# A change to a kernel

A Trainium2 kernel in raw Bass. Each change is traced through the code before it is run; then its result is given, and at the end why.

## The inputs

From the reference program:

~~~python
D_MODEL = 1024
BATCH = 1
SEQ = 1024
DEPTH = 2
DEC_BATCH = 1
DEC_SEQ = 32
PAST_LEN = 512
CHUNK = 64
N_EVEN = (DEPTH + 1) // 2
N_ODD = DEPTH // 2
SSM_WIDTH = D_MODEL // 2
SSM_GROUP = 16
SSM_GROUPS = SSM_WIDTH // SSM_GROUP
SSM_STATE = 64
DT_MIN = 1e-3
DT_MAX = 1e-1
HEAD_DIM = 64
N_HEADS = (D_MODEL // 2) // HEAD_DIM
N_KV_HEADS = 2
GQ = N_HEADS // N_KV_HEADS
WINDOW = 128
WINDOW_CHUNKS = WINDOW // CHUNK
ROPE_THETA = 10000.0
EVEN_IN = SSM_WIDTH + (N_HEADS + 2 * N_KV_HEADS) * HEAD_DIM
CONV_WIDTH = 3
N_MEM = 256
X_HEADS = 4
X_HEAD_DIM = D_MODEL // X_HEADS
D_FF = 2816
EPS = 1e-6
NEG = -1e30
kernel_name = 'hybrid_s5_swa_shortconv_stream_step'
F32 = jnp.float32
~~~

The reference program's inputs, by name, type and shape:

~~~text
x_prompt: float32 [1, 1024, 1024]
x_sample: float32 [1, 32, 1024]
mem_prompt: float32 [1, 256, 1024]
cache_win_k: float32 [1, 1, 128, 2, 64]
cache_win_v: float32 [1, 1, 128, 2, 64]
state_ssm_re: float32 [1, 1, 32, 64]
state_ssm_im: float32 [1, 1, 32, 64]
state_conv_mix: float32 [1, 1, 2, 1024]
state_conv_ffn: float32 [2, 1, 2, 2816]
cache_mem_k: float32 [2, 1, 256, 4, 256]
cache_mem_v: float32 [2, 1, 256, 4, 256]
norm_mix: float32 [2, 1024]
norm_xattn: float32 [2, 1024]
norm_ffn: float32 [2, 1024]
norm_final: float32 [1024]
w_in_even: float32 [1, 1024, 1280]
w_out_even: float32 [1, 1024, 1024]
ssm_a_re: float32 [1, 32, 64]
ssm_a_im: float32 [1, 32, 64]
ssm_log_dt: float32 [1, 32, 64]
ssm_b_re: float32 [1, 32, 64, 16]
ssm_b_im: float32 [1, 32, 64, 16]
ssm_c_re: float32 [1, 32, 16, 64]
ssm_c_im: float32 [1, 32, 16, 64]
ssm_d: float32 [1, 32, 16]
w_glu: float32 [1, 512, 512]
attn_sinks: float32 [1, 8]
w_in_odd: float32 [1, 1024, 3072]
conv_mix_w: float32 [1, 3, 1024]
w_out_odd: float32 [1, 1024, 1024]
xattn_wq: float32 [2, 1024, 1024]
xattn_wkv: float32 [2, 1024, 2048]
xattn_wo: float32 [2, 1024, 1024]
ffn_w_up: float32 [2, 1024, 5632]
ffn_conv_w: float32 [2, 3, 2816]
ffn_w_down: float32 [2, 2816, 1024]
~~~

## The kernel

This version passes the check below. Parts that the changes do not touch are left out, as marked.

~~~python
from contextlib import ExitStack
import numpy as np
import concourse.bass as bass
from concourse import mybir
F32, F32R, I32 = mybir.dt.float32, mybir.dt.float32r, mybir.dt.int32
ALU = mybir.AluOpType
ACT = mybir.ActivationFunctionType
AX = mybir.AxisListType
P = 128
D, KT = 1024, 8
SEQ, DEC = 1024, 32
NCH, CW = 3, 354
TW = NCH * CW
S0 = TW - DEC
# ... lines 15 to 17 left out
CK, NCK = 8, SEQ // 8
CC = NCK + 1 + DEC // CK
# ... lines 20 to 27 stand in the diff
N0, T0 = {}, {}
_n = _t = 0
for _name, _b, _tl in PHASES:
    N0[_name], T0[_name] = _n, _t
# ... lines 32 to 36 left out
for _name, _w in [("g_mix0", 8), ("g_x0", 8), ("g_f0", 8), ("g_mix1", 8), ("g_x1", 8), ("g_f1", 8), ("g_fin", 8),
                  ("cm_w", 24), ("cm_s", 16), ("cf_w0", 66), ("cf_s0", 44), ("cf_w1", 66), ("cf_s1", 44),
                  ("sink", 8), ("a_re", 16), ("a_im", 16), ("log_dt", 16), ("h0_re", 16), ("h0_im", 16)]:
# ... lines 40 to 46 stand in the diff
        self.sem, self.n = sem, len(names)
        self.k = {x: i + 1 for i, x in enumerate(names)}
    def at(self, name, i=0):
        return self.sem, i * self.n + self.k[name]
GAIN = {"inp": "g_mix0", "x0": "g_x0", "f0": "g_f0", "c1": "g_mix1", "x1": "g_x1", "f1": "g_f1", "fin": "g_fin"}
QSLOT = {"k": 0, "q0": 1, "q1": 0, "q2": 1, "q3": 0}
# ... lines 53 to 59 left out
def build(nc, a):
    with ExitStack() as ctx:
        cursor = [16512]
        def place(name, shape, dt=F32, offset=None):
            size = (4 * int(np.prod(shape[1:])) + 31) // 32 * 32
            if offset is None:
                offset = cursor[0]
                cursor[0] += size
            return nc.alloc_sbuf_tensor_at(name, shape, dt, offset=(offset + 31) // 32 * 32)
        def region(start, limit):
            start = (start + 31) // 32 * 32
            pos = [start]
            def put(name, shape, dt=F32):
                t = place(name, shape, dt, offset=pos[0])
                pos[0] += (4 * int(np.prod(shape[1:])) + 31) // 32 * 32
                assert pos[0] <= limit, (name, pos[0] - limit)
                return t
            return put
# ... lines 78 to 88 left out
        hh_off = cursor[0]
        HH = place("HH", [P, 2, TW], F32R)
        HL = place("HL", [P, 2, TW], F32R)
        hh_end = cursor[0]
        rstd_off = cursor[0]
        RSTD = place("RSTD", [P, TW])
# ... lines 95 to 101 left out
        arena, end = cursor[0], 229344
        put = region(arena, end)
# ... lines 104 to 107 left out
        WX = place("WX", [P, 2, BLK], offset=arena)
        WHX = put("WHX", [P, 2, BLK], F32R)
        WLX = [put("WLX0", [P, BLK], F32R), place("WLX1", [P, BLK], F32R, offset=rstd_off + 4 * TW)]
        XR = place("XR", [P, KT, TW], offset=x_end - 4 * KT * TW)
        put = region(16512, xh_off)
        PR, PI = put("PR", [P, 16, 8, 16]), put("PI", [P, 16, 8, 16])
# ... lines 114 to 131 stand in the diff
        put = region(16512, xh_off)
        MR2 = put("MR2", [P, KT, NMEM])
        WK = [put(f"WK{x}", [P, BLK]) for x in range(6)]
        put = region(arena, end)
        UJ = put("UJ", [P, 4, CK, CC])
        Q = put("Q", [P, 4, TW])
        KB = put("KB", [P, 1408])
        VB = put("VB", [P, 11, P])
# ... lines 140 to 144 left out
        KS = place("KS", [P, 512], offset=vtt_off)
# ... lines 146 to 148 left out
        put = region(hh_off, hh_end)
        COS, SIN = put("COS", [P, TW]), put("SIN", [P, TW])
        QR = put("QR", [P, 2, TW])
        UG = place("UG", [P, 32, CC], offset=arena)
        SB = place("SB", [P, 2, 8, 256], offset=wh_off)
        PT = place("PT", [P, 8, 2, P], offset=rstd_off)
        put = region(xh_off, x_end)
# ... lines 156 to 161 left out
        put = region(hh_off, hh_end)
        S1, S2 = put("S1", [P, 16, NCK + DEC // CK]), put("S2", [P, 16, NCK + DEC // CK])
        GY = place("GY", [P, 4, TW], offset=hh_off)
        put = region(arena + 4 * 4 * CK * CC, end)
        GH, GL = put("GH", [P, 4, TW], F32R), put("GL", [P, 4, TW], F32R)
        put = region(arena, end)
# ... lines 168 to 176 left out
        put = region(arena + (2 * 4 * TW + 31) // 32 * 32, end)
# ... lines 178 to 183 left out
        PS = ctx.enter_context(nc.psum_tensor("PS", [P, 8, 512], F32))
# ... lines 185 to 189 left out
        def kv_slot(s):
            return (WR[:, s, :], WH[:, s, :], WL[:, s, :]) if s < 2 else (WX[:, s - 2, :], WHX[:, s - 2, :], WLX[s - 2][:])
# ... lines 192 to 202 left out
        w_hi, w_lo = sem("w_hi"), sem("w_lo")
        tile_done = sem("tile_done")
        kv_copy, kv_out = sem("kv_copy"), [sem(f"kv_out{x}") for x in range(2)]
# ... lines 206 to 209 left out
        par_vec, par_pe, par_act = (sem("par_" + x) for x in ("vec", "pe", "act"))
        c_ld, b_ld, d_ld = sem("par_c_load"), sem("par_b_load"), sem("par_d_load")
        zero_out, rot_out, cm_out, tm_out = sem("zeros_out"), sem("rotations_out"), sem("cm_out"), sem("tm_out")
# ... lines 213 to 216 left out
        n_act, n_sum, n_lo, n_tot, n_rs = {}, {}, {}, {}, {}
        for q in NORMS:
            n_act[q] = Steps(sem(f"norm_{q}_act"), [s + str(m) for m in range(KT) for s in ({"inp": ["sq", "hi"], "fin": ["sq"]}.get(q, ["sq", "hi"]))])
# ... lines 220 to 223 left out
        add = {q: sem(f"add_{q}") for q in ADDS}
# ... lines 225 to 234 left out
        ivec = Steps(sem("inp_vec"), names)
        iact = Steps(sem("inp_act"), [x + s for x in INP for s in {"u": "PS", "V": "ab"}.get(x[0], "")])
        zeroed, tm_made = sem("mixer_zeroed"), sem("tm_made")
        mix_ld, uj_out, ug_in = sem("mix_loads"), sem("u_to_dram"), sem("u_by_group")
# ... lines 239 to 242 left out
        ab_act = Steps(sem("values_act"), ["PTa", "PTb", "YB"])
        ab_vec = Steps(sem("values_vec"), ["sum", "rec", "PTc", "PTd", "OS"])
        ab_pe = Steps(sem("values_pe"), ["PTa", "PTb", "PTc", "PTd", "PV", "OT"])
        ssm_ld, cm_ld = sem("ssm_loads"), sem("ssm_cm_load")
# ... lines 247 to 249 left out
        y_out, y_in, small_out = sem("y_to_dram"), sem("y_back"), sem("new_state_out")
# ... lines 251 to 265 left out
            xp[l] = Steps(sem(f"x{l}_pe"), skew([("S", 0), ("T", 2)], 11, {4: "Vs", 8: "Va"}, "Vb"))
# ... lines 267 to 282 left out
        mark = {"H": 26, "S": 30, "inp": KT - 1}
        block = ctx.enter_context(nc.Block())
        @block.vector
        def _(dv):
            def chain(s):
                count = [0]
                def do(ins):
                    count[0] += 1
                    ins.then_inc(s, 1)
                    dv.wait_ge(s, count[0])
                    return count[0]
# ... lines 294 to 298 left out
            for h in range(2):
                k = slice(4 * h, 4 * h + 4)
                dv.wait_ge(mem_hi, h + 1)
                dv.tensor_tensor(ML[:, k, :], MR[:, k, :], MH[:, k, :].bitcast(F32), ALU.subtract).then_inc(mem_lo, 1)
            def kv_low(n):
                raw, h, l = kv_slot(n % 4)
                dv.wait_ge(w_hi, n + 1)
                dv.tensor_tensor(l, raw, h.bitcast(F32), ALU.subtract).then_inc(w_lo, 1)
            step = chain(par_vec)
            low, spent = [0], [0]
# ... lines 309 to 315 stand in the diff
                return done
            for _ in range(2):
                kv_low(low[0])
                low[0] += 1
            dv.wait_ge(ld, 16)
            R = [AS[:, k, :] for k in range(17)]
# ... lines 322 to 344 left out
            def angles():
# ... lines 346 to 361 left out
                do(dv.tensor_scalar(p, z, CCOS[0], None, ALU.mult))
                for c in CCOS[1:]:
# ... lines 364 to 372 stand in the diff
                                        op0=ALU.mult, op1=ALU.subtract).then_inc(n_lo[q], 1)
            def last_adds(ph, first_tile, nxt):
                for m in range(KT + 1):
                    if m < KT:
                        dv.wait_ge(tile_done, first_tile + m)
                        dv.wait_ge(add[ph], ADDS[ph] - 2 * KT + m + 1)
# ... lines 379 to 401 stand in the diff
                return [x[:, 0:16 * w].rearrange("p (t w) -> p t w", t=16) for x in tmp]
            def first_powers():
                do(dv.memset(AR[:, :, 0], 1.0))
                do(dv.memset(AI[:, :, 0], 0.0))
                do(dv.tensor_tensor(AR[:, :, 1], rho, cs, ALU.mult))
                do(dv.tensor_tensor(AI[:, :, 1], rho, sn, ALU.mult))
                for w in (1, 2, 4):
                    cmul(AR[:, :, w + 1:2 * w + 1], AI[:, :, w + 1:2 * w + 1], AR[:, :, 1:w + 1], AI[:, :, 1:w + 1],
                         AR[:, :, w:w + 1].to_broadcast([P, 16, w]), AI[:, :, w:w + 1].to_broadcast([P, 16, w]), *temps(w), w=16 * w)
                do(dv.tensor_tensor(RHO8[:], rho, rho, ALU.mult))
                for _ in range(2):
                    do(dv.tensor_tensor(RHO8[:], RHO8[:], RHO8[:], ALU.mult))
                for i in range(3):
                    o = (ERP[:, :, 1], EIP[:, :, 1]) if i == 2 else (cs, sn)
                    cmul(*o, cs, sn, cs, sn, *R[12:16])
                do(dv.memset(ERP[:, :, 0], 1.0))
                do(dv.memset(EIP[:, :, 0], 0.0))
            def rotations(widths):
                for w in widths:
                    cmul(ERP[:, :, w + 1:2 * w + 1], EIP[:, :, w + 1:2 * w + 1], ERP[:, :, 1:w + 1], EIP[:, :, 1:w + 1],
                         ERP[:, :, w:w + 1].to_broadcast([P, 16, w]), EIP[:, :, w:w + 1].to_broadcast([P, 16, w]), *temps(w), w=16 * w)
                return step.count[0]
            def pw(x, j):
                return x[:, :, j:j + 8].unsqueeze(3).to_broadcast([P, 16, 8, 16])
            def ch(x):
                return x[:].unsqueeze(2).to_broadcast([P, 16, 8, 16])
# ... lines 428 to 439 stand in the diff
                nr, den, d2, fr, fi, q1, q2 = R[10:17]
                ai = AI[:, :, 1]
                do(dv.tensor_scalar(nr, AR[:, :, 1], -1.0, None, ALU.add))
                do(dv.tensor_tensor(den, lr, lr, ALU.mult))
                do(dv.tensor_tensor(d2, li, li, ALU.mult))
                do(dv.tensor_tensor(den, den, d2, ALU.add))
                do(dv.reciprocal(den, den))
                do(dv.tensor_tensor(q1, nr, lr, ALU.mult))
                do(dv.tensor_tensor(q2, ai, li, ALU.mult))
                do(dv.tensor_tensor(fr, q1, q2, ALU.add))
                do(dv.tensor_tensor(fr, fr, den, ALU.mult))
                do(dv.tensor_tensor(q1, ai, lr, ALU.mult))
                do(dv.tensor_tensor(q2, nr, li, ALU.mult))
                do(dv.tensor_tensor(fi, q1, q2, ALU.subtract))
                do(dv.tensor_tensor(fi, fi, den, ALU.mult))
                def b16(x):
                    return x.unsqueeze(2).to_broadcast([P, 16, 16])
                dv.wait_ge(c_ld, 32)
                do(dv.memset(CRD[:], 0.0))
                do(dv.memset(NCID[:], 0.0))
                for q in range(2):
                    r, c = slice(64 * q, 64 * q + 64), slice(16 * q, 16 * q + 16)
                    do(dv.tensor_copy(CRD[r, :, c], CR[r]))
                    do(dv.tensor_scalar(NCID[r, :, c], CI[r], -1.0, None, ALU.mult))
                dv.wait_ge(b_ld, 32)
                t = [T3[:].rearrange("p t i c -> p (t i c)")[:, 256 * k:256 * k + 256].rearrange("p (t w) -> p t w", t=16) for k in range(4)]
                cmul(BBR[:], BBI[:], b16(fr), b16(fi), BR[:], BI[:], *t)
            def powers_re():
                do(dv.tensor_tensor(PR[:], pw(AR, 0), ch(BBR), ALU.mult))
                do(dv.tensor_tensor(T3[:], pw(AI, 0), ch(BBI), ALU.mult))
                do(dv.tensor_tensor(PR[:], PR[:], T3[:], ALU.subtract))
            def powers_im():
                do(dv.tensor_tensor(PI[:], pw(AR, 0), ch(BBI), ALU.mult))
                do(dv.tensor_tensor(T3[:], pw(AI, 0), ch(BBR), ALU.mult))
                mark["P"] = do(dv.tensor_tensor(PI[:], PI[:], T3[:], ALU.add))
            def impulse_rows():
                dv.wait_ge(par_kr, 1)
# ... lines 477 to 489 stand in the diff
                    if x in ("q2", "q3"):
                        dv.wait_ge(*ivec.at({"q2": "rot_q0", "q3": "rot_q1"}[x]))
                    dv.tensor_tensor(tiled(QR[:, QSLOT[x], :]), ps, tiled(RSTD[:]), ALU.mult).then_inc(ivec.sem, 1)
                elif x == "v":
# ... lines 494 to 505 stand in the diff
                    dst = LNV[:] if y == "k" else Q[:, int(y[1]), :]
                    qr = QR[:, QSLOT[y], :]
                    dv.tensor_tensor(tiled(dst), ps, tiled(SIN[:]), ALU.mult).then_inc(ivec.sem, 1)
                    dv.wait_ge(*ivec.at(y))
                    dv.tensor_tensor(qr, qr, COS[:], ALU.mult).then_inc(ivec.sem, 1)
                    dv.wait_ge(*ivec.at("cos_" + y))
                    if y == "k":
                        dv.tensor_tensor(KB[:, P:P + SEQ], LNV[:, 0:SEQ], qr[:, 0:SEQ], ALU.add).then_inc(ivec.sem, 1)
# ... lines 514 to 538 stand in the diff
                if scores:
                    if not (isinstance(k, int) and k < 2):
                        dv.wait_ge(*ab_pe.at("PTd", k - 2))
                    for b in range(4):
                        dv.wait_ge(*aa_pe.at(f"S{b}", k))
                        dv.scalar_tensor_tensor(out=SB[0:nq, s, 2 * b:2 * b + 2, :], in0=PS[0:nq, b, :].rearrange("p (h k) -> p h k", h=2),
                                                scalar=0.125, in1=MASK[0:nq, kind, :].unsqueeze(1).to_broadcast([nq, 2, 256]),
# ... lines 546 to 556 left out
                if scores:
# ... lines 558 to 560 left out
                    dv.tensor_tensor(SMX[0:nq, s, 0:8], SMX[0:nq, s, 0:8], col("sink", 0, 8)[0:nq], ALU.max).then_inc(aa_vec.sem, 1)
                    dv.wait_ge(*aa_vec.at("maxs", k))
                    dv.tensor_scalar(SMX[0:nq, s, 8:16], SMX[0:nq, s, 0:8], -1.0, None, ALU.mult).then_inc(aa_vec.sem, 1)
                    dv.tensor_tensor(SMX[0:nq, s, 40:48], col("sink", 0, 8)[0:nq], SMX[0:nq, s, 0:8], ALU.subtract).then_inc(aa_vec.sem, 1)
                if values:
                    dv.wait_ge(*ab_pe.at("PV", j))
# ... lines 567 to 581 stand in the diff
                for lo, w, init in ((1, NCK, None), (NCK + 2, DEC // CK, ("h0_re", "h0_im"))):
                    for t in range(8 * half, 8 * half + 8):
# ... lines 584 to 590 stand in the diff
            dv.wait_ge(ssm_rot, mark["S"])
            dv.memset(GY[:, :, SEQ:S0], 0.0).then_inc(glu_vec.sem, 1)
            for j in range(4):
                dv.wait_ge(*glu_act.at(f"bh{j}"))
                dv.tensor_tensor(XL[:, j, :], Q[:, j, :], XH[:, j, :].bitcast(F32), ALU.subtract).then_inc(glu_vec.sem, 1)
# ... lines 596 to 617 left out
            def cross(l, prev, nxt):
# ... lines 619 to 629 left out
                def split(i):
# ... lines 631 to 637 left out
                def attend(i, more=True):
                    tile = i * 10 + (t0 + 3)
                    for k in range(12):
                        t = k
                        if t < 9:
                            nq = query_tile(t)[0]
# ... lines 644 to 650 left out
                        if 0 <= t < 9:
                            nq = query_tile(t)[0]
# ... lines 653 to 657 left out
                        if 0 <= t < 9:
                            nq, c0, _ = query_tile(t)
# ... lines 660 to 712 left out
            def ffn(l, nxt):
# ... lines 714 to 732 left out
                def low(g, e):
# ... lines 734 to 761 left out
            def conv(nxt):
# ... lines 763 to 792 left out
                def group(g, t):
                    def between():
                        for m in range(KT):
                            dv.wait_ge(tile_done, t + (2 + m))
                            if not isinstance(g, int):
                                dv.wait_ge(add[q], g * 8 + (m - 15))
                            dv.tensor_tensor(tiled(X[:, m, :]), tiled(X[:, m, :]), pset((1 + m) % 2), ALU.add).then_inc(add[q], 1)
# ... lines 800 to 816 left out
        def _(pe):
# ... lines 818 to 854 left out
            def impulses():
                pe.wait_ge(par_vec, mark["P"])
# ... lines 857 to 859 left out
                    mm = pe.matmul(o, PI[:, t].rearrange("p i c -> p (i c)"), NCID[:, t, :], start=False, stop=True, skip_group_check=True)
                mm.then_inc(par_kr, 1)
# ... lines 862 to 870 stand in the diff
            def quad(part, q, first=False):
                for s in range(4):
                    pe.wait_ge(w_lo, q * 4 + (s + 1))
                    _, h, l = kv_slot(s)
                    if part % 2 == 0:
                        if not (first and s < 2):
                            pe.wait_ge(kv_copy, q * 4 + (s - 1))
# ... lines 878 to 896 left out
            pe.wait_ge(kv_copy, 16)
            evac = {x: iact.at("VTb") if x == "VT" else ivec.at("sin_" + x[1:] if x[0] == "R" else x) for x in INP}
            n = N0["inp"]
            for j, x in enumerate(INP):
# ... lines 901 to 907 stand in the diff
                    for t in range(9):
                        w = P if t < 8 else DEC
                        c0 = t * P if t < 8 else S0
                        mm = pe.transpose(PS[0:w, 3 * s + t // 4, (t % 4) * P:(t % 4 + 1) * P], VTT[:, c0:c0 + w], IDENT[:])
                    mm.then_inc(tile_done, 1)
                elif x[0] == "R":
                    pe.wait_ge(*ivec.at(x[1:]))
                    if x == "Rk":
# ... lines 916 to 918 left out
                    mm.then_inc(tile_done, 1)
                else:
                    tile_a(n, n % 2, s, split="inp" if j == 0 else None, rest="inp" if j == 1 else None)
# ... lines 922 to 928 stand in the diff
                    pe.wait_ge(m2_ld, 16)
                    if p:
# ... lines 931 to 941 left out
            def att(k, s, nq=P, values=True, scores=True, vb=None, pair=None):
# ... lines 943 to 976 left out
                if pair is not None:
                    kv_pair(pair, 3)
# ... lines 979 to 982 left out
            def values(k):
                if isinstance(k, int):
# ... lines 985 to 998 stand in the diff
                    if k >= 3:
                        pe.wait_ge(ssm_copy, k - 2)
                    for q in range(2):
# ... lines 1002 to 1012 stand in the diff
            pe.wait_ge(*ab_act.at("YB", 8))
            pe.wait_ge(k2_copy, 8)
            for g in range(32):
# ... lines 1016 to 1018 left out
                o = PS[:, b, 0:CC]
# ... lines 1020 to 1024 left out
            for b in range(4):
                pe.wait_ge(*glu_vec.at(f"bl{2 * (b // 2) + 1}"))
                block_b(n + b, b % 2, [(add["out"], max(4 * b + o - 1, 1)) if 4 * b + o >= 2 else (ssm_act, 32) for o in range(4)],
                        H=XH, L=XL, k0=2 * (b // 2))
# ... lines 1029 to 1041 left out
            for b in range(4):
                pe.wait_ge(*glu_vec.at(f"lo{2 * (b // 2) + 1}"))
                block_b(n + b, b % 2, [(add["out"], 16 + 4 * b + o - 1) if 4 * b + o >= 2 else glu_act.at(f"sig{2 + o}") for o in range(4)],
                        H=XH, L=XL, k0=4 + 2 * (b // 2))
            def cross(l):
# ... lines 1047 to 1068 left out
                def attend(i, more=True):
# ... lines 1070 to 1075 left out
                    for k in range(11):
                        t = k
                        if t < 9:
                            nq, c0, st = query_tile(t)
# ... lines 1080 to 1091 left out
                        if 0 <= t < 9:
                            nq = query_tile(t)[0]
# ... lines 1094 to 1219 left out
        def _(sp):
# ... lines 1221 to 1251 left out
            stream(N0["inp"] + 2, N0["outb"] + 2)
            sp.wait_ge(tile_done, T0["outb"])
            sp.wait_ge(rot_out, 32)
            for t, nm in ((ER, "er"), (EI, "ei"), (TMR, "tm")):
                if nm == "tm":
                    sp.wait_ge(*ivec.at("rot_q3"))
                    sp.wait_ge(par_vec, mark["C"])
# ... lines 1259 to 1269 stand in the diff
                for b in range(2):
                    sp.dma_start(WK[2 * (p % 3) + b][:], a["w"][KV_LATER + 2 * p + b]).then_inc(k2_ld[p % 3], 16)
# ... lines 1272 to 1295 left out
        def _(pool):
# ... lines 1297 to 1299 left out
            def sum_squares(q, m):
# ... lines 1301 to 1304 left out
                else:
                    pool.wait_ge(n_sum[q], m)
                    pool.tensor_tensor(RSTD[:], RSTD[:], sq, ALU.add).then_inc(n_sum[q], 1)
            done = [0]
            def blocks(upto):
                lo, hi = done[0] // 2, upto // 2
                with pool.Fori(lo, hi) as i:
# ... lines 1312 to 1322 stand in the diff
                rot[0] += 1
                ins.then_inc(ssm_rot, 1)
                pool.wait_ge(ssm_rot, rot[0])
            rot = [0]
            segments = ((1, NCK, 0), (NCK + 2, DEC // CK, NCK))
# ... lines 1328 to 1355 left out
            def memory_blocks(l, n):
                def low():
# ... lines 1358 to 1383 left out
        def _(act):
            def hi_block(n, s):
                act.wait_ge(w_raw[s], (n - s) * 8 + (16 - 8 * N0["inp"]))
                act.activation(WH[:, s, :], WR[:, s, :], ACT.Copy).then_inc(w_hi, 1)
            def step(n, s, tiles):
                act.wait_ge(tile_done, tiles)
                hi_block(n + 2, s)
# ... lines 1391 to 1399 stand in the diff
                    if m >= 2:
                        act.wait_ge(n_sum[q], m - 1)
                    act.activation(SQ[:, m % 2, :], X[:, m, :], ACT.Square).then_inc(n_act[q].sem, 1)
                if q != "fin":
                    act.activation(XH[:, m, :], X[:, m, :], ACT.Copy, scale=col(GAIN[q], m)).then_inc(n_act[q].sem, 1)
# ... lines 1405 to 1414 left out
            def kv_hi(s, q):
                act.wait_ge(kv_raw[s], q * 16 + 16)
                raw, h, _ = kv_slot(s)
                act.activation(h, raw, ACT.Copy).then_inc(w_hi, 1)
            def kv_block(part, q, s):
# ... lines 1420 to 1424 left out
                if part % 2 == 0:
                    act.activation(KVS[:, part % 2, bass.ds(q * 4 + (s - 8 * part), 1), :].rearrange("p o m -> p (o m)"),
                                   PS[:, 3 * (s % 2), 0:NMEM], ACT.Copy).then_inc(kv_copy, 1)
                elif s % 2:
                    for mt in range(2):
                        act.activation(KVS[:, part % 2, bass.ds(q * 4 + (s - 1 - 8 * part), 2), mt * P:(mt + 1) * P],
                                       PS[:, VALUE_BANKS[s // 2][mt], 0:256].rearrange("p (b c) -> p b c", b=2), ACT.Copy).then_inc(kv_copy, 1)
            def input_powers():
                act.wait_ge(tile_done, T0["outb"])
# ... lines 1434 to 1440 stand in the diff
                act.dma_start(t[:], a[nm]).then_inc(c_ld, 16)
            for part in range(2):
                for q in (2 * part, 2 * part + 1):
                    for s in range(4):
                        b = 4 * q + s
                        kv_block(part, q, s)
                        if b < KT:
                            act.dma_start(XR[:, b, :], a["x"][:, b, :]).then_inc(x_ld[b], 16)
                        if b in NORM_AT:
                            m = NORM_AT.index(b)
# ... lines 1451 to 1464 stand in the diff
            act.dma_start(VB[:, 9, :], a["past_v"]).then_inc(mix_ld, 16)
            n = N0["inp"]
            for j, x in enumerate(INP):
                if x in INP_BLOCKS:
                    if n < N0["outb"] - 2:
                        step(n, n % 2, T0["inp"] + j + 1)
                    n += 1
                if j == 0:
                    rstd("inp")
                if x == "VT":
                    s = j % 2
                    act.wait_ge(tile_done, T0["inp"] + j + 1)
# ... lines 1477 to 1494 stand in the diff
                        act.dma_start(a["tm"][r:P, i, :], KR[0:P - r, :]).then_inc(tm_out, 16)
                if x[0] == "u":
                    t = int(x[1])
# ... lines 1498 to 1503 stand in the diff
                    act.dma_start(a["k_new"][:, P:P + DEC], KB[:, 1280:1312]).then_inc(small_out, 16)
                    act.dma_start(a["v_new"][:, 0:P], VTT[:, SEQ - P:SEQ]).then_inc(small_out, 16)
                    act.dma_start(a["v_new"][:, P:P + DEC], VTT[:, S0:TW]).then_inc(small_out, 16)
            def queries(k, nq=P):
                cols = slice(S0, TW) if isinstance(k, int) and k == 8 else slice(k * P, k * P + P) if isinstance(k, int) else bass.ds(k * P, P)
                return Q[:, :, cols]
            def stage(k, nq=P):
# ... lines 1511 to 1513 left out
                act.activation(QS[:, :, 0:nq], queries(k), ACT.Copy).then_inc(aq.sem, 1)
                for g in range(2):
# ... lines 1516 to 1522 stand in the diff
                        act.wait_ge(*ab_pe.at(nm, j))
                        act.activation(PT[:, 2 * b:2 * b + 2, :, 0:nj], PS[:, 4 + b, :].rearrange("p (h k q) -> p h k q", h=2, k=2)[:, :, :, 0:nj],
# ... lines 1525 to 1532 stand in the diff
                        act.activation(SB[0:nq, s, h, :], SB[0:nq, s, h, :], ACT.Exp, bias=SMX[0:nq, s, 8 + h:9 + h],
                                       accum_out=SMX[0:nq, s, 16 + h:17 + h]).then_inc(aa_act.sem, 1)
                    act.activation(SMX[0:nq, s, 24:32], SMX[0:nq, s, 40:48], ACT.Exp).then_inc(aa_act.sem, 1)
                if values:
                    act.wait_ge(*ab_pe.at("OT", j))
                    act.nop(nofuse=True)
                    act.activation(Q[:, :, S0:TW] if not scores else queries(j), PS[:, 4, :].rearrange("p (j q) -> p j q", j=4)[:, :, 0:nj],
                                   ACT.Copy).then_inc(ab_act.sem, 1)
            def kv_evac(p):
                act.wait_ge(k2_done, p + 1)
                if p:
                    act.wait_ge(k2_out, 16 * p)
                else:
                    act.wait_ge(small_out, 64)
                o = PS[:, 7, :] if p < 4 else PS[:, 7, :].rearrange("p (m b c) -> p b m c", m=2, b=2)
# ... lines 1548 to 1573 stand in the diff
            for g in range(32):
                act.wait_ge(ssm_y, 1 + g)
                act.activation(UG[:, g, :], PS[:, g % 8, 0:CC], ACT.Copy).then_inc(ssm_act, 1)
            act.wait_ge(ssm_act, 32)
            act.wait_ge(ssm_rot, mark["S"])
            for j in range(4):
                act.activation(XH[:, j, :], Q[:, j, :], ACT.Copy).then_inc(glu_act.sem, 1)
# ... lines 1581 to 1618 left out
            def cross(l, nxt):
# ... lines 1620 to 1636 left out
                def attend(i, more=True):
# ... lines 1638 to 1641 left out
                    for k in range(11):
                        t = k
                        if t < 9:
                            nq = query_tile(t)[0]
# ... lines 1646 to 1651 left out
                        if 0 <= t < 9:
                            nq, c0, _ = query_tile(t)
# ... lines 1654 to 1757 left out
def _layout(i):
# ... lines 1759 to 1765 left out
    pair = np.array([h * 64 + d for j in range(4) for h in (j, j + 4) for d in range(64)])
    we = f["w_in_even"][0]
    u, q, k, v = we[:, :512], we[:, 512:1024][:, pair], we[:, 1024:1152], we[:, 1152:1280]
    inp = {"k": kblocks(k)[0], "v": kblocks(v)[0]}
# ... lines 1770 to 1805 left out
    def put(name, x):
        c, n = COLS[name]
        cols[:, c:c + n] = x.reshape(P, n)
    for nm, key in (("mix", "norm_mix"), ("x", "norm_xattn"), ("f", "norm_ffn")):
# ... lines 1810 to 1818 left out
    for nm, key in (("a_re", "ssm_a_re"), ("a_im", "ssm_a_im"), ("log_dt", "ssm_log_dt")):
# ... lines 1820 to 1891 left out
~~~

## The check

Each version is built for the chip and then run in the instruction-level simulator with its race detector on. The run must end, and the outputs must be finite and agree with the reference within bounds. A version can fail by a data race, a semaphore race, a deadlock, NaN or inf, wrong values, a read of memory that it has not written, or a refusal by the build. The simulator fills memory that was never written with NaN and refuses most reads of bytes that still belong to an earlier tile.

## Change 1, to the kernel above

~~~diff
--- before.py
+++ after.py
@@ -20,8 +20,8 @@
 NEG = -1e30
 BLK = 1024
 VALUE_BANKS = ((4, 5), (0, 3))
-KV_DVE = 12
-NORM_AT = (5, 6, 8, 9, 10, 11, 12, 13)
+KV_PACED = 12
+NORM_AT = (2, 4, 5, 6, 7, 8, 9, 11)
 KV_LATER = 16
 PHASES = [("kv", 16, 16), ("inp", 10, 16), ("outb", 4, 16), ("glu", 2, 4), ("outa", 4, 16), ("x0", 16, 40), ("f0", 66, 132),
           ("c1", 32, 56), ("x1", 16, 40), ("f1", 66, 132)]
@@ -40,7 +40,7 @@
     COLS[_name] = (_c, _w)
     _c += _w
 NCOL = _c
-INP = ["k", "v", "Rk", "q0", "VT", "q1", "Rq0", "q2", "Rq1", "q3", "Rq2", "u0", "Rq3", "u1", "u2", "u3"]
+INP = ["u0", "u1", "u2", "u3", "k", "v", "Rk", "q0", "VT", "q1", "Rq0", "q2", "Rq1", "q3", "Rq2", "Rq3"]
 INP_BLOCKS = [x for x in INP if x[0] != "R" and x != "VT"]
 class Steps:
     def __init__(self, sem, names):
@@ -114,18 +114,18 @@
         er_off = 16512 + 2 * 4 * 16 * P
         ERP, EIP = put("ERP", [P, 16, NCK + 1]), put("EIP", [P, 16, NCK + 1])
         AI = put("AI", [P, 16, 9])
-        SQN = place("SQN", [P, 2, TW], offset=er_off)
+        SQN = place("SQN", [P, KT, TW], offset=16512)
         T1, T2 = place("T1", [P, 16, 8, 16], offset=er_off), place("T2", [P, 16, 8, 16], offset=er_off + 4 * 16 * P)
-        put = region(arena, arena + 4 * 4 * CK * CC)
+        q_off = arena + 4 * 4 * CK * CC
+        put = region(q_off, q_off + 4 * 4 * TW)
         T3 = put("T3", [P, 16, 8, 16])
         BBR, BBI = put("BBR", [P, 16, 16]), put("BBI", [P, 16, 16])
         CRD, NCID = put("CRD", [P, 16, 32]), put("NCID", [P, 16, 32])
         BR, BI = put("BR", [P, 16, 16]), put("BI", [P, 16, 16])
-        T4 = place("T4", [P, 16, 8, 16], offset=hh_off)
-        put = region(hh_off + 2 * 4 * TW, hh_end)
-        KR, DD = put("KR", [P, 512]), put("DD", [16, 512])
+        KR = place("KR", [P, 512], offset=q_off + 4 * (16 * P + 2 * 256 + 2 * 512))
         put = region(end - 4128, end)
         CR, CI = put("CR", [P, 16, 16]), put("CI", [P, 16, 16])
+        DD = place("DD", [16, 512], offset=end - 4128)
         AS = put("AS", [P, 17, 16])
         ASI = put("ASI", [P, 16], I32)
         AR = put("AR", [P, 16, 9])
@@ -309,7 +309,7 @@
             def do(ins, w=16):
                 done = step(ins)
                 spent[0] += 200 + 1.2 * w
-                if spent[0] >= 1300 and low[0] < KV_DVE:
+                if spent[0] >= 1300 and low[0] < KV_PACED:
                     kv_low(low[0])
                     low[0] += 1
                     spent[0] = 0
@@ -364,9 +364,6 @@
                     do(dv.scalar_tensor_tensor(out=p, in0=p, scalar=c, in1=z, op0=ALU.add, op1=ALU.mult))
                 do(dv.scalar_tensor_tensor(out=cs, in0=p, scalar=1.0, in1=sg, op0=ALU.add, op1=ALU.mult))
             angles()
-            while low[0] < KV_DVE:
-                kv_low(low[0])
-                low[0] += 1
             def norm_lo(q, m):
                 dv.wait_ge(*n_act[q].at(f"hi{m}"))
                 dv.scalar_tensor_tensor(out=XL[:, m, :], in0=(XR if q == "inp" else X)[:, m, :], scalar=col(GAIN[q], m), in1=XH[:, m, :].bitcast(F32),
@@ -379,23 +376,29 @@
                         dv.tensor_tensor(tiled(X[:, m, :]), tiled(X[:, m, :]), pset(m % 2), ALU.add).then_inc(add[ph], 1)
                     if m >= 1 and nxt != "fin":
                         norm_lo(nxt, m - 1)
+            split = 0
+            for n in range(low[0] - 1, N0["inp"]):
+                if n >= low[0]:
+                    kv_low(n)
+                while split < KT and NORM_AT[split] + 4 <= n:
+                    norm_lo("inp", split)
+                    split += 1
+            assert split == KT
+            low[0] = N0["inp"]
             do_sum = chain(n_sum["inp"])
-            for m in range(KT):
-                norm_lo("inp", m)
-                if m == 1:
-                    do_sum(dv.tensor_tensor(RSTD[:], SQN[:, 0, :], SQN[:, 1, :], ALU.add))
-                elif m:
-                    do_sum(dv.tensor_tensor(RSTD[:], RSTD[:], SQN[:, m % 2, :], ALU.add))
+            do_sum(dv.tensor_tensor(RSTD[:], SQN[:, 0, :], SQN[:, 1, :], ALU.add))
+            for m in range(2, KT):
+                do_sum(dv.tensor_tensor(RSTD[:], RSTD[:], SQN[:, m, :], ALU.add))
             assert mark["inp"] == do_sum.count[0]
             zero = chain(zeroed)
-            dv.wait_ge(kv_copy, 16)
-            dv.wait_ge(tile_done, N0["inp"])
-            for s in kv_out:
-                dv.wait_ge(s, 16)
-            zero(dv.memset(KB[:, 0:P], 0.0))
-            zero(dv.memset(KB[:, 1312:1408], 0.0))
-            zero(dv.memset(VB[:, 0, :], 0.0))
-            mark["Z"] = zero(dv.memset(VB[:, 10, :], 0.0))
+            def zero_pads():
+                dv.wait_ge(kv_copy, 16)
+                for s in kv_out:
+                    dv.wait_ge(s, 16)
+                zero(dv.memset(KB[:, 0:P], 0.0))
+                zero(dv.memset(KB[:, 1312:1408], 0.0))
+                zero(dv.memset(VB[:, 0, :], 0.0))
+                mark["Z"] = zero(dv.memset(VB[:, 10, :], 0.0))
             tt = [T[:].rearrange("p t i c -> p (t i c)") for T in (PR, PI)]
             tmp = [tt[0][:, 0:1024], tt[0][:, 1024:2048], tt[1][:, 0:1024], tt[1][:, 1024:2048]]
             def temps(w):
@@ -428,12 +431,12 @@
             def readout_re():
                 dv.wait_ge(rot_out, 32)
                 do(dv.tensor_tensor(T1[:], pw(AR, 1), ch(CR), ALU.mult))
-                do(dv.tensor_tensor(T4[:], pw(AI, 1), ch(CI), ALU.mult))
-                do(dv.tensor_tensor(T1[:], T1[:], T4[:], ALU.subtract))
+                do(dv.tensor_tensor(T3[:], pw(AI, 1), ch(CI), ALU.mult))
+                do(dv.tensor_tensor(T1[:], T1[:], T3[:], ALU.subtract))
             def readout_im():
                 do(dv.tensor_tensor(T2[:], pw(AI, 1), ch(CR), ALU.mult))
-                do(dv.tensor_tensor(T4[:], pw(AR, 1), ch(CI), ALU.mult))
-                do(dv.tensor_tensor(T2[:], T2[:], T4[:], ALU.add))
+                do(dv.tensor_tensor(T3[:], pw(AR, 1), ch(CI), ALU.mult))
+                do(dv.tensor_tensor(T2[:], T2[:], T3[:], ALU.add))
                 mark["C"] = do(dv.tensor_scalar(T2[:], T2[:], -1.0, None, ALU.mult))
             def input_weights():
                 lr, li = col("a_re", 0, 16), col("a_im", 0, 16)
@@ -477,13 +480,22 @@
                 do(dv.tensor_copy(KR[:], PS[:, 6, :]))
                 dv.wait_ge(d_ld, 16)
                 mark["K"] = do(dv.tensor_tensor(KR[0:16, :], KR[0:16, :], DD[:], ALU.add))
+            first_powers()
             for j, x in enumerate(INP):
                 ps = pset(j % 2)
                 if x != "VT":
                     dv.wait_ge(tile_done, T0["inp"] + j + 1)
                 if j == 0:
                     dv.wait_ge(n_rs["inp"], 6)
+                if x == "Rk":
                     dv.wait_ge(mix_ld, 96)
+                    dv.wait_ge(*iact.at("u3S"))
+                if x == "Rq3":
+                    dv.wait_ge(tm_out, 16 * CK)
+                if x == "q3":
+                    dv.wait_ge(small_out, 64)
+                    dv.wait_ge(tile_done, T0["inp"] + INP.index("VT") + 1)
+                    mark["KS"] = zero(dv.memset(KS[:], 0.0))
                 if x in ("k", "q0", "q1", "q2", "q3"):
                     if x == "q1":
                         dv.wait_ge(*ivec.at("rotS_k"))
@@ -494,12 +506,9 @@
                     dv.tensor_tensor(tiled(VTT[:]), ps, tiled(RSTD[:]), ALU.mult).then_inc(ivec.sem, 1)
                 elif x[0] == "u":
                     t = int(x[1])
-                    if t == 1:
-                        dv.wait_ge(small_out, 64)
-                        dv.wait_ge(tile_done, T0["inp"] + INP.index("VT") + 1)
-                        mark["KS"] = zero(dv.memset(KS[:], 0.0))
                     zero(dv.memset(UJ[:, t, :, NCK:NCK + 1], 0.0))
-                    dv.wait_ge(*(ivec.at("rotS_k") if t == 0 else iact.at(f"u{t - 1}S")))
+                    if t:
+                        dv.wait_ge(*iact.at(f"u{t - 1}S"))
                     dv.tensor_tensor(tiled(LNV[:]), ps, tiled(RSTD[:]), ALU.mult).then_inc(ivec.sem, 1)
                 elif x[0] == "R":
                     y = x[1:]
@@ -514,25 +523,22 @@
                         dv.tensor_tensor(KB[:, 1280:1312], LNV[:, S0:TW], qr[:, S0:TW], ALU.add).then_inc(ivec.sem, 1)
                     else:
                         dv.tensor_tensor(dst, dst, qr, ALU.add).then_inc(ivec.sem, 1)
-                if x == "k":
-                    first_powers()
-                elif x == "v":
-                    rotations((1, 2, 4, 8, 16))
+                if x == "u0":
+                    rotations((1, 2, 4, 8, 16, 32))
+                elif x == "u1":
+                    mark["E"] = rotations((64,))
+                    zero_pads()
+                elif x == "u2":
+                    input_weights()
+                elif x == "u3":
+                    powers_re()
+                elif x == "k":
+                    powers_im()
                 elif x == "Rk":
-                    rotations((32,))
+                    readout_re()
                 elif x == "q0":
-                    mark["E"] = rotations((64,))
-                elif x == "q1":
-                    input_weights()
-                elif x == "q2":
-                    powers_re()
-                elif x == "q3":
-                    powers_im()
-                elif x == "Rq3":
-                    readout_re()
-                elif x == "u1":
                     readout_im()
-                elif x == "u2":
+                elif x == "Rq0":
                     impulse_rows()
             def att(k, s, nq=P, kind=1, values=True, scores=True):
                 j, z, nj = k - 1, 1 - s, P
@@ -567,15 +573,13 @@
                     dv.wait_ge(*ab_vec.at("rec", j))
                     dv.tensor_tensor(OS[0:nj, :].rearrange("p (h d) -> p h d", h=8), PS[0:nj, 6, :].rearrange("p (h d) -> p h d", h=8),
                                      SMX[0:nj, z, 48:56].unsqueeze(2).to_broadcast([nj, 8, 64]), ALU.mult).then_inc(ab_vec.sem, 1)
-            att(0, 0, kind=0, values=False)
-            att(1, 1)
-            att(2, 0)
             dv.memset(HR[:, :, 0], 0.0).then_inc(ssm_scan, 1)
             dv.memset(HI[:, :, 0], 0.0).then_inc(ssm_scan, 1)
             for k in range(32):
                 dv.wait_ge(ssm_v, k + 1)
                 dv.tensor_copy((HR, HI)[k % 2][:, k // 2, 1:CC + 1], PS[:, 4 + k % 3, 0:CC]).then_inc(ssm_copy, 1)
-            for k in (3, 4, 5):
+            att(0, 0, kind=0, values=False)
+            for k in (1, 2, 3):
                 att(k, k % 2)
             dv.wait_ge(ssm_rot, 12)
             for half in range(2):
@@ -584,7 +588,9 @@
                         for s, h, nm in ((S1, HR, 0), (S2, HI, 1)):
                             dv.tensor_tensor_scan(h[:, t, lo:lo + w], RHO8[:, t:t + 1].to_broadcast([P, w]), s[:, t, 0 if init is None else NCK:][:, 0:w],
                                                   col(init[nm], t) if init else 0.0, ALU.mult, ALU.add).then_inc(ssm_scan, 1)
-                att(6 + half, half)
+                att(4 + half, half)
+            for k in (6, 7):
+                att(k, k % 2)
             att(8, 0, nq=DEC, kind=2)
             att(9, 1, scores=False)
             dv.wait_ge(*ab_act.at("YB", 8))
@@ -862,9 +868,9 @@
             def transposes():
                 for ri in range(2):
                     for tq in range(4):
-                        b = 4 + (4 * ri + tq) % 4
-                        if 4 * ri + tq >= 4:
-                            pe.wait_ge(par_act, 4 * ri + tq - 3)
+                        b = 6 + tq % 2
+                        if 4 * ri + tq >= 2:
+                            pe.wait_ge(par_act, 4 * ri + tq - 1)
                         for t in range(4):
                             mm = pe.transpose(PS[:, b, t * P:(t + 1) * P], (PR, PI)[ri][:, 4 * tq + t].rearrange("p i c -> p (i c)"), IDENT[:])
                         mm.then_inc(par_pe, 1)
@@ -901,7 +907,7 @@
                 s = j % 2
                 if j >= 2:
                     pe.wait_ge(*evac[INP[j - 2]])
-                if x == "u1":
+                if x == "q1":
                     impulses()
                 if x == "VT":
                     pe.wait_ge(*ivec.at("v"))
@@ -922,7 +928,6 @@
                     n += 1
                     if j == 0:
                         norm_total("inp", (0, 1))
-            pe.wait_ge(*ivec.at("u3"))
             def kv_pair(p, piece):
                 if piece == 0:
                     pe.wait_ge(k2_ld[p % 3], 32 * (p // 3) + 32)
@@ -985,14 +990,11 @@
                     return lambda kt: VB[:, k + kt, :]
                 return lambda kt: VB[:, bass.ds(k + kt, 1), :].rearrange("p o d -> p (o d)")
             pe.wait_ge(par_vec, mark["K"])
-            att(0, 0, values=False)
             transposes()
             pe.wait_ge(par_act, 8)
-            att(1, 1, vb=values(0))
-            att(2, 0, vb=values(1), pair=0)
-            pe.wait_ge(ssm_ld, 48)
             pe.wait_ge(ug_in, 128)
-            pe.wait_ge(*ab_act.at("YB", 1))
+            for x in ("sin_q2", "sin_q3"):
+                pe.wait_ge(*ivec.at(x))
             for t in range(16):
                 for ri in range(2):
                     k = 2 * t + ri
@@ -1002,11 +1004,14 @@
                         mm = pe.matmul(PS[64 * q:64 * q + 64, 4 + k % 3, 0:CC], BT[:, ri, t, 64 * q:64 * q + 64], UG[:, 2 * t + q, :],
                                        start=True, stop=True)
                     mm.then_inc(ssm_v, 1)
+            att(0, 0, values=False)
             pe.wait_ge(ssm_copy, 32)
+            for k in (1, 2):
+                att(k, k % 2, vb=values(k - 1), pair=k - 1)
             for k in range(3, 8):
-                att(k, k % 2, vb=values(k - 1), pair=k - 2)
-            att(8, 0, nq=DEC, vb=values(7), pair=6)
-            att(9, 1, scores=False, vb=values(9), pair=7)
+                att(k, k % 2, vb=values(k - 1), pair=k - 1)
+            att(8, 0, nq=DEC, vb=values(7), pair=7)
+            att(9, 1, scores=False, vb=values(9))
             pe.wait_ge(ssm_rot, mark["H"])
             pe.wait_ge(cm_ld, 32)
             pe.wait_ge(tm_made, 1)
@@ -1259,11 +1264,6 @@
                     sp.wait_ge(tm_out, 16 * CK)
                     sp.wait_ge(zero_out, 16 * 11)
                 sp.dma_start(t[:], a[nm]).then_inc(ssm_ld, 16)
-            sp.wait_ge(*iact.at("u3S"))
-            sp.dma_start(a["uj"].rearrange("(t g) c j k -> (g c) t (j k)", g=8), UJ[:].rearrange("p t j c -> p t (j c)")).then_inc(uj_out, 16)
-            sp.wait_ge(uj_out, 16)
-            for r in range(CK):
-                sp.dma_start(UG[16 * (7 - r):16 * (7 - r) + 16, :, :], a["uj"].rearrange("g c j k -> j c g k")[r]).then_inc(ug_in, 16)
             sp.wait_ge(par_act, 8)
             sp.wait_ge(cm_out, 64)
             def kv_load(p):
@@ -1312,11 +1312,7 @@
                     for s in (0, 1):
                         lo_block(i * 2 + s, s)
                 done[0] = upto
-            pool.wait_ge(w_lo, KV_DVE)
-            for n in range(KV_DVE, N0["inp"]):
-                raw, h, l = kv_slot(n % 4)
-                pool.wait_ge(w_hi, n + 1)
-                pool.tensor_tensor(l, raw, h.bitcast(F32), ALU.subtract).then_inc(w_lo, 1)
+            pool.wait_ge(w_lo, N0["inp"])
             done[0] = N0["inp"]
             blocks(N0["outb"])
             def do(ins):
@@ -1391,9 +1387,7 @@
             def norm_tile(q, m, x_final):
                 act.wait_ge(*x_final)
                 if q == "inp":
-                    if m >= 2:
-                        act.wait_ge(n_sum[q], max(1, m - 2))
-                    act.activation(SQN[:, m % 2, :], XR[:, m, :], ACT.Square).then_inc(n_act[q].sem, 1)
+                    act.activation(SQN[:, m, :], XR[:, m, :], ACT.Square).then_inc(n_act[q].sem, 1)
                     act.activation(XH[:, m, :], XR[:, m, :], ACT.Copy, scale=col(GAIN[q], m)).then_inc(n_act[q].sem, 1)
                     return
                 if q != "inp":
@@ -1434,7 +1428,7 @@
                 for k in range(8):
                     act.wait_ge(par_pe, k + 1)
                     act.activation(BT[:, k // 4, 4 * (k % 4):4 * (k % 4) + 4, :].rearrange("p t c -> p (t c)"),
-                                   PS[:, 4 + k % 4, :], ACT.Copy).then_inc(par_act, 1)
+                                   PS[:, 6 + k % 2, :], ACT.Copy).then_inc(par_act, 1)
             for s in range(4):
                 kv_hi(s, 0)
             for t, nm in ((CR, "c_re"), (CI, "c_im")):
@@ -1451,14 +1445,14 @@
                             norm_tile("inp", m, (x_ld[m], 16))
                 act.wait_ge(kv_copy, 8 * part + 8)
                 act.dma_start(a["memkv"][part], KVS[:, part % 2].rearrange("p b m -> p (b m)")).then_inc(kv_out[part], 16)
-            for t, nm in ((BR, "b_re"), (BI, "b_im")):
-                act.dma_start(t[:], a[nm]).then_inc(b_ld, 16)
             act.wait_ge(ld, 32)
             act.wait_ge(ready, 2)
             act.dma_start(COS[:], a["cos"]).then_inc(mix_ld, 16)
             act.dma_start(SIN[:], a["sin"]).then_inc(mix_ld, 16)
             for s in kv_out:
                 act.wait_ge(s, 16)
+            for t, nm in ((BR, "b_re"), (BI, "b_im")):
+                act.dma_start(t[:], a[nm]).then_inc(b_ld, 16)
             act.dma_start(ROT[:], a["rot"]).then_inc(mix_ld, 16)
             act.dma_start(MASK[:], a["mask"]).then_inc(mix_ld, 16)
             act.dma_start(KB[:, 1152:1280], a["past_k"]).then_inc(mix_ld, 16)
@@ -1477,18 +1471,21 @@
                     act.wait_ge(zeroed, mark["Z"])
                     act.activation(VB[:, 1:9, :].rearrange("p (b s) c -> p b (s c)", b=2), PS[:, 3 * s:3 * s + 2, :], ACT.Copy).then_inc(iact.sem, 1)
                     act.activation(VB[0:DEC, 10, :], PS[0:DEC, 3 * s + 2, 0:P], ACT.Copy).then_inc(iact.sem, 1)
-                if x == "q2":
+                if x == "u3":
                     act.wait_ge(par_vec, mark["E"])
                     for d, t in ((a["er"], ERP), (a["ei"], EIP)):
                         act.dma_start(d, t[:]).then_inc(rot_out, 16)
-                if x == "u1":
-                    act.wait_ge(*ivec.at("rot_q3"))
+                if x == "q0":
+                    act.wait_ge(uj_out, 16)
+                    for r in range(CK):
+                        act.dma_start(UG[16 * (7 - r):16 * (7 - r) + 16, :, :], a["uj"].rearrange("g c j k -> j c g k")[r]).then_inc(ug_in, 16)
+                if x == "q1":
+                    act.wait_ge(par_vec, mark["C"])
                     act.dma_start(DD[:], a["d_diag"]).then_inc(d_ld, 16)
-                if x == "u3":
-                    act.wait_ge(par_vec, mark["C"])
                     for ri, t in enumerate((T1, T2)):
                         for h in range(2):
                             act.dma_start(pair_rows(ri, h, h), t[64 * h:64 * h + 64].rearrange("p t j h -> p t (j h)")).then_inc(cm_out, 16)
+                if x == "q3":
                     act.wait_ge(par_vec, mark["K"])
                     for i in range(CK):
                         r = 16 * (7 - i)
@@ -1498,6 +1495,9 @@
                     act.wait_ge(*ivec.at(x))
                     act.activation(UJ[:, t, :, 0:NCK], LNV[:, 0:SEQ].rearrange("p (c j) -> p j c", j=CK), ACT.Copy).then_inc(iact.sem, 1)
                     act.activation(UJ[:, t, :, NCK + 1:CC], LNV[:, S0:TW].rearrange("p (c j) -> p j c", j=CK), ACT.Copy).then_inc(iact.sem, 1)
+                if x == "u3":
+                    act.wait_ge(*iact.at("u3S"))
+                    act.dma_start(a["uj"].rearrange("(t g) c j k -> (g c) t (j k)", g=8), UJ[:].rearrange("p t j c -> p t (j c)")).then_inc(uj_out, 16)
                 if x == "q1":
                     act.wait_ge(*ivec.at("rotS_k"))
                     act.dma_start(a["k_new"][:, 0:P], KB[:, 1024:1152]).then_inc(small_out, 16)
@@ -1516,7 +1516,7 @@
                     r = slice(64 * g, 64 * g + 64)
                     act.activation(KS[r, 256 * g:256 * g + 256], KB[r, 1152:1408] if nq < P else KB[r, k * P:k * P + 256] if isinstance(k, int)
                                    else KB[r, bass.ds(k * P, 256)], ACT.Copy).then_inc(aq.sem, 1)
-            def att(k, s, nq=P, values=True, scores=True, then=P, between=None):
+            def att(k, s, nq=P, values=True, scores=True, then=P):
                 j, z, nj = k - 1, 1 - s, P if scores else DEC
                 if values:
                     for b, nm in enumerate(("PTa", "PTb")):
@@ -1525,8 +1525,6 @@
                                        ACT.Copy).then_inc(ab_act.sem, 1)
                 if then:
                     stage(k + 1, then)
-                if between:
-                    between()
                 if scores:
                     act.wait_ge(*aa_vec.at("ds", k))
                     for h in range(8):
@@ -1548,26 +1546,25 @@
                 act.activation(KV2[:] if p < 4 else KV2[:].rearrange("p (b m c) -> p b m c", b=2, m=2), o, ACT.Copy).then_inc(k2_copy, 1)
                 act.wait_ge(k2_copy, p + 1)
                 act.dma_start(a["memkv"][2 + p // 4][:, (p % 4) * 512:(p % 4) * 512 + 512], KV2[:]).then_inc(k2_out, 16)
+            input_powers()
             act.wait_ge(*ivec.at("rot_q3"))
             act.wait_ge(*iact.at("VTb"))
             act.wait_ge(zeroed, mark["KS"])
             stage(0)
-            att(0, 0, values=False, between=input_powers)
+            att(0, 0, values=False)
             att(1, 1)
-            att(2, 0)
             kv_evac(0)
             act.wait_ge(ssm_ld, 48)
             act.activation(TM[:].rearrange("p g (j h) -> p j g h", j=CK), TMR[:].rearrange("p j (g h) -> p j g h", g=32),
                            ACT.Copy).then_inc(tm_made, 1)
-            for k in range(3, 7):
+            for k in range(2, 7):
                 att(k, k % 2)
-                kv_evac(k - 2)
+                kv_evac(k - 1)
             att(7, 1, then=DEC)
-            kv_evac(5)
+            kv_evac(6)
             att(8, 0, nq=DEC, then=0)
-            kv_evac(6)
+            kv_evac(7)
             att(9, 1, scores=False, then=0)
-            kv_evac(7)
             act.wait_ge(*ab_pe.at("PTd", 8))
             for s in (0, 1):
                 hi_block(N0["outb"] + s, s)
~~~

### Trace

1. Hunks in order.
- Constants: `KV_PACED = 12`; `NORM_AT` moves earlier, to blocks 2..11.
- `INP`: u0..u3 first, `Rq3` last.
- Places: SQN [P,8,TW] at 16512; T3, BBR, BBI, CRD, NCID, BR, BI at `q_off` (Q); KR over BR/BI; DD over CR/CI; T4 removed.
- DVE: takes all 16 w_lo, norm_lo interleaved, sums after; `zero_pads()` in u1; readout uses T3; parameter stages and the mix_ld, small_out waits move; a tm_out wait is new at Rq3; scan copies go before att(0).
- PE: transposes on banks 6/7; impulses at q1; ssm_v before att(0); pairs start at att(1).
- SP: loses uj and UG DMAs. Pool: loses its w_lo work. ACT: gains those DMAs, issues BR/BI after kv_out, runs input_powers first, shifts kv_evac by one.

2. SQN bytes. TW = 1062, so SQN is 8·4248 = 33984 bytes, 16512 to 50496. PR/PI fill 16512..32896, ERP/EIP 32896..49408, AI 49408..49984. SQN covers all of them. First writer of those is `first_powers()` (AI, ERP, temps in PR/PI), now placed after the sums. Each `norm_lo` waits `hi{m}`, which ACT issues after `sq{m}`, so all squares exist before `SQN[:, 0, :]` is read; `do_sum` waits for each sum. Count: 1 + 6 = 7 = `mark["inp"]`. The old `n_sum` wait in norm_tile protected a two-slot ring; eight slots need none.

3. Can the interleaving block? `NORM_AT[split] + 4` gives 6, 8, 9, 10, 11, 12, 13, 15; the loop ends at n = 15, so split reaches 8. kv_low(6) precedes norm_lo(0), which needs ACT at b = 2, and hence PE tiles fed by w_lo no higher than 6. At n = 15, norm_lo(7) needs ACT at b = 11. ACT issues XR[b] at b = 0..7, never after its NORM_AT. If angles() stops at low < 12, the range starts at low−1 and fills the rest. No cycle. Pool waits `w_lo` 16 before adding its own increments, so the counter has one writer at a time.

4. UJ and kv_out. `zero(dv.memset(UJ[:, 0, ...` at u0 precedes zero_pads' kv_out wait. Could KVS still be leaving through that arena? KVS's place is left out. DVE first waits `n_rs["inp"], 6`; ACT calls `rstd("inp")` at j = 0 after `for s in kv_out: act.wait_ge(s, 16)`. PE also passed `kv_copy, 16` before tile 17. The memset is ordered to the extent rstd supplies the n_rs counts, whose body is hidden; ACT's own UJ writes follow kv_out directly.

5. Zeroed counts: u0 1, u1 2, pads 3..6 (Z = 6), u2 7, u3 8, KS 9. ACT takes marks symbolically. Pads are KB 0:128, 1312:1408 and VB rows 0, 10; the past loads write KB 1152:1280 and VB row 9, disjoint.

6. Offsets within Q: T3 0..8192, BBR/BBI to 10240, CRD/NCID to 14336, BR/BI to 16384, KR 14336..16384. Q0 0..4248, Q1 ..8496, Q2 ..12744, Q3 ..16992.
- T3 is last used by readout_im at q0 (j = 7); Q0 is written at Rq0 (j = 10).
- BBR/BBI end with powers_im at k.
- CRD/NCID are read by PE impulses at q1; DVE waits `par_kr, 1` in impulse_rows at Rq0, before Rq2 writes Q2.
- KR is written at Rq0, after BR/BI were used at u2. Its DMAs leave at ACT q3, and DVE waits `tm_out, 16 * CK` at Rq3 before Q3.
- BR/BI loads follow kv_out; input_weights runs after zero_pads. Every reuse has its own wait.

7. DD is 2048 bytes at end−4128, exactly CR+CI; AS begins after it. ACT loads it after mark C, the end of readout_im, the last CR/CI reader.

8. LNV and QR. u1..u3 wait for the prior `u{t-1}S`; Rk waits u3S before sin_k writes LNV. q1 (j = 9) waits rotS_k (j = 6), q2 waits rot_q0 (10 before 11), q3 waits rot_q1 (12 before 13). mix_ld 96 is now awaited at Rk, where COS and SIN are first read by DVE. PE's preparation for Rk is left out.

9. UJ to UG, both 17024 bytes at arena. ACT waits u3S, issues uj; at q0 waits `uj_out, 16`, then writes UG. The Trainium skill's DMA page says one queue does not order dependent DMAs and the completion semaphore must be awaited; it is. PE waits `ug_in, 128`.

10. Crossing waits: ACT q1 needs C (DVE q0); DVE Rq0 needs d_ld (ACT q1) and par_kr (PE q1, needing P from DVE k). ACT q3 needs K (DVE Rq0); DVE Rq3 needs tm_out (ACT q3). DVE q3 needs small_out (ACT q1). ACT u3 needs E (DVE u1); DVE Rk needs rot_out. Each points backward in the tile order.

11. PSUM. Transposes: index 2 waits par_act 1, index 7 waits 6, ACT reads `6 + k % 2`, matching. Bank 6 held impulses; mark K follows its copy. Rq2 occupies banks 0–2, Rq3 3–5; PE waits sin_q2 and sin_q3 before ssm_v on 4–6. At k = 3 ssm_copy 1 frees bank 4, at 31 it waits 29. `ssm_copy, 32` precedes att(1)'s value banks; att(0) uses 0–3. Bank 7 is free of transposes by par_act 8 when pair 0 starts. No collision appears.

12. Removed PE waits `ssm_ld, 48` and YB 1: does something downstream lean on ssm_ld? PE's loop reads only BT and UG. ACT still waits ssm_ld before TM. Pool's reads of ER/EI begin in left-out lines; whether Pool waits ssm_ld itself cannot be seen.

13. Tail order. PE pairs k−1 for k = 1..8 give p = 0..7; ACT evacuates 0 after att(1), 1..5 after att(2..6), 6 and 7 after att(7), att(8). DVE runs att 0..9 in order, waiting ssm_rot 12 after att(3), while ACT makes TM before att(2). SP's k2 loads wait par_act 8 and cm_out, so PR/PI and T1/T2 are free. HR memsets follow DVE's tile_done for Rq3, so XH/XL's readers are done.

14. Every visible reuse closes. The riskiest new access is KR inside Q3, closed by `dv.wait_ge(tm_out, 16 * CK)`. Residual doubt lies in hidden Pool waits and zero_out sources. The forecast is a pass.

Verdict before the run: it passes the check (chance of passing: 77 in 100).

### Result

The version passed the check. It also gave the right result on a Trainium2 chip.

## Why change 1 passed

A near version read memory that it had not written, or went out of bounds:

~~~text
RuntimeError: Attempt to read data for psum tensor PS (id: 1) accessed memory that's partially uninitialized
~~~

From that version to this one:

~~~diff
--- before.py
+++ after.py
@@ -1429,5 +1429,5 @@
                     act.wait_ge(par_pe, k + 1)
                     act.activation(BT[:, k // 4, 4 * (k % 4):4 * (k % 4) + 4, :].rearrange("p t c -> p (t c)"),
-                                   PS[:, 4 + k % 4, :], ACT.Copy).then_inc(par_act, 1)
+                                   PS[:, 6 + k % 2, :], ACT.Copy).then_inc(par_act, 1)
             for s in range(4):
                 kv_hi(s, 0)
~~~

The place most easily broken is the input-weight transposes on two banks. PE writes them at `b = 6 + tq % 2`. Since tq runs 0..3 twice, the sequence is 6, 7, 6, 7 for all eight. ACT copies them to BT from `PS[:, 6 + k % 2, :]` after `par_pe, k + 1`, so reader and writer name the same bank. `pe.wait_ge(par_act, 4 * ri + tq - 1)` from the third transpose group on keeps a bank until ACT has copied it. Each group writes 4·128 = 512 columns, the whole bank that ACT reads.

The near version left ACT at `4 + k % 4`: banks 4, 5, 6, 7. At k = 0 it reads all 512 columns of bank 4, which no transpose writes. The last printed user there, Rq3 (j = 15, set 3..5), fills CW = 354 columns, leaving 354..511 uncovered; the printed value copies read only `0:256` of bank 4. That fits "partially uninitialized"; the message names only PS, but the BT copy is the only line that differs between the two versions, so it is the refused read; that bank 4 is the bank refused is likely, not named. The old kernel used `4 + k % 4` on both engines.

The rule is the checker's refusal of never-written bytes, shown by the message; the bank match comes from the code.

The trace in hindsight. Step 11 decided it: "ACT reads `6 + k % 2`, matching", with par_act 1 at index 2 and 6 at index 7. The byte sums recount: SQN to 50496, KR 14336..16384 inside Q, UG and UJ 17024 each; zeroed marks Z = 6 and KS = 9. Step 4 rests on the hidden rstd body and KVS place, step 8 on PE's hidden Rk lines, step 12 on Pool's hidden waits, and step 13's HR remark on a place not printed. The pass settles those doubts for this version in the simulator's run, and the chip gave the right result. The trace did not note that each transpose group fills all 512 columns.

To carry over. When a change moves a producer to other PSUM banks, recompute the bank index on the consumer for every trip, and check that the columns it reads are all written there first.
